# A change to a kernel

A Trainium2 kernel in raw Bass. Each change is traced through the code before it is run; then its result is given, and at the end why.

## The inputs

From the reference program:

~~~python
D_MODEL = 1024
BATCH = 1
SEQ = 512
DEPTH = 2
N_EVEN = (DEPTH + 1) // 2
N_ODD = DEPTH // 2
ALPHA = (2 * DEPTH) ** 0.25
BETA = (8 * DEPTH) ** -0.25
LN_EPS = 1e-5
MLSTM_HEADS = 4
RET_HEADS = 4
HEAD_DIM = D_MODEL // 8
MLSTM_W = MLSTM_HEADS * HEAD_DIM
RET_W = RET_HEADS * HEAD_DIM
CHUNK = 128
CONV_WIDTH = 4
IN0_SPLITS = (MLSTM_W, 2 * MLSTM_W, 3 * MLSTM_W, 4 * MLSTM_W,
              4 * MLSTM_W + MLSTM_HEADS, 4 * MLSTM_W + 2 * MLSTM_HEADS,
              4 * MLSTM_W + 2 * MLSTM_HEADS + RET_W,
              4 * MLSTM_W + 2 * MLSTM_HEADS + 2 * RET_W,
              4 * MLSTM_W + 2 * MLSTM_HEADS + 3 * RET_W)
IN0_COLS = 4 * MLSTM_W + 2 * MLSTM_HEADS + 4 * RET_W
DIL_HEADS = 8
DIL_DH = D_MODEL // 16
DIL_W = DIL_HEADS * DIL_DH
DIL_CONFIGS = ((128, 1), (512, 4), (2048, 16))
IN1_COLS = len(DIL_CONFIGS) * 3 * DIL_W
N_EXPERTS = 32
N_GROUPS = 4
EXPERTS_PER_GROUP = N_EXPERTS // N_GROUPS
TOP_K = 2
D_EXPERT = D_MODEL // 4
MOE_BLOCK = 128
def setup_inputs(seed: int = 0) -> dict:
    key = jax.random.key(seed)
    ks = jax.random.split(key, 18)
    f32 = jnp.float32
    def nrm(k, shape, scale):
        return jax.random.normal(k, shape, f32) * scale
    return {
        "x": nrm(ks[0], (BATCH, SEQ, D_MODEL), 1.0),
        "w_in_even": nrm(ks[1], (N_EVEN, D_MODEL, IN0_COLS), D_MODEL ** -0.5),
        "i_bias": nrm(ks[2], (N_EVEN, MLSTM_HEADS), 0.1),
        "f_bias": jnp.linspace(3.0, 6.0, MLSTM_HEADS)[None] + nrm(ks[3], (N_EVEN, MLSTM_HEADS), 0.1),
        "conv_w": nrm(ks[4], (N_EVEN, CONV_WIDTH, 2 * MLSTM_W), CONV_WIDTH ** -0.5),
        "conv_b": nrm(ks[5], (N_EVEN, 2 * MLSTM_W), 0.02),
        "mlstm_norm_g": 1.0 + nrm(ks[6], (N_EVEN, MLSTM_W), 0.02),
        "ret_norm_g": 1.0 + nrm(ks[7], (N_EVEN, RET_W), 0.02),
        "w_out_even": nrm(ks[8], (N_EVEN, MLSTM_W + RET_W, D_MODEL), (MLSTM_W + RET_W) ** -0.5 * BETA),
        "w_in_odd": nrm(ks[9], (N_ODD, D_MODEL, IN1_COLS), D_MODEL ** -0.5),
        "w_out_odd": nrm(ks[10], (N_ODD, DIL_W, D_MODEL), DIL_W ** -0.5 * BETA),
        "router_w": nrm(ks[11], (D_MODEL, N_EXPERTS), D_MODEL ** -0.5),
        "router_bias": nrm(ks[12], (N_EXPERTS,), 0.01),
        "w_gate": nrm(ks[13], (DEPTH, N_EXPERTS, D_MODEL, D_EXPERT), D_MODEL ** -0.5),
        "w_up": nrm(ks[14], (DEPTH, N_EXPERTS, D_MODEL, D_EXPERT), D_MODEL ** -0.5),
        "w_down": nrm(ks[15], (DEPTH, N_EXPERTS, D_EXPERT, D_MODEL), D_EXPERT ** -0.5 * BETA),
        "ln_g": 1.0 + nrm(ks[16], (DEPTH, 2, D_MODEL), 0.02),
        "ln_b": nrm(ks[17], (DEPTH, 2, D_MODEL), 0.02),
    }
def setup_inputs(seed=0):
    import zlib
    import numpy as np
    out = dict(_drawn_inputs(seed))
    spreads = {}
    factors = {'i_bias': 200.0, 'conv_b': 3.12, 'ret_norm_g': 3.468}
    for name, (base, spread) in spreads.items():
        noise = np.random.default_rng([zlib.crc32(name.encode()), seed]).standard_normal(out[name].shape)
        drawn = base * np.exp(spread * noise) if base else spread * noise
        out[name] = __import__('jax').numpy.asarray(drawn.astype(out[name].dtype))
    for name, factor in factors.items():
        out[name] = (out[name] * factor).astype(out[name].dtype)
    return out
~~~

## The kernel

This version passes the check below. Parts that the changes do not touch are left out, as marked.

~~~python
import concourse.bass as bass
from concourse import mybir
from contextlib import ExitStack, contextmanager
class Count:
    def __init__(self, eng, name="count"):
        self.eng, self.reg = eng, eng.alloc_register(name)
    def wait(self, sem, value, met):
        self.eng.reg_mov(self.reg, value)
        value = self.eng.snap(self.reg)
        self.eng.wait_ge(met, 1)
        self.eng.wait_ge(sem, value)
class Order:
    def __init__(self, eng, sem, count=None):
        self.eng, self.sem, self.n, self.loop = eng, sem, 0, None
        self.count = count or Count(eng)
    def __call__(self, ins, plain=False):
# ... lines 17 to 30 left out
def trunk(nc, x, w_in_even, i_bias, f_bias, conv_w, conv_b, mlstm_norm_g, ret_norm_g, w_out_even,
# ... lines 32 to 36 left out
    P = 128
    T, D = x.shape[1], x.shape[2]
    NT, KT = T // P, D // P
    HD = D // 8
    NH = 4
    VW = HD + 1
    DH = D // 16
    E, EG = w_gate.shape[1], 8
# ... lines 45 to 51 left out
    ALPHA = 4.0 ** 0.25
    EPS = 1e-5
    BIG = 1e30
    C = 512
# ... lines 56 to 62 left out
    with ctx:
        KB = 1024
        BASE = 20 * KB
        class Zone:
            def __init__(self, start, size):
                self.at, self.end = start, start + size
            def take(self, name, shape, dt):
                n = 1
                for s in shape[1:]:
                    n *= s
                n *= 2 if dt == bf16 else 4
                t = nc.alloc_sbuf_tensor_at(name, shape, dt, offset=self.at)
                self.at += (n + 31) // 32 * 32
# ... lines 76 to 81 stand in the diff
        mask = const.take("mask", [P, P], f32)
        near = const.take("near", [P, 2, 256], f32)
        before = const.take("before", [P, P], bf16)
        ones_bf = const.take("ones_bf", [P, P], bf16)
        rw = const.take("rw", [P, KT, E], f32)
        rb = const.take("rb", [P, E], f32)
        row128 = const.take("row128", [P, P], f32)
        thr = const.take("thr", [P, 8], f32)
        e64 = const.take("e64", [P, E], f32)
        dst_of = const.take("dst_of", [P, 2, NT], f32)
        lgam = const.take("lgam", [P, NH], f32)
        nslope = const.take("nslope", [P, 8], f32)
        cw = const.take("cw", [P, 8, 5], f32)
        gb = const.take("gb", [64, 1], f32)
        sel4 = const.take("sel4", [4, NH, P], f32)
        cwr = Zone(const.at, 4 * KB).take("cwr", [5, D], f32)
        lngb_z = Zone(const.at, 8 * KB)
        aoh = lngb_z.take("aoh", [P, 8, P], f32)
        bv = lngb_z.take("bv", [P, 8, NCOL], f32)
        eq = lngb_z.take("eq", [P, 8, NCOL], f32)
# ... lines 102 to 107 stand in the diff
        rstd = low.take("rstd", [P, 16], f32)
        nmr = low.take("nmr", [P, 16], f32)
        nwt = low.take("nwt", [P, 16], f32)
        one = const.take("one", [P, 1], f32)
        warm = const.take("warm", [1, 1], f32)
        h = Zone(BASE + 18 * KB, 16 * KB).take("h", [P, NT, D], f32)
        z = Zone(BASE + 18 * KB, 16 * KB)
        pt = [z.take(f"pt{i}", [P, 1280], f32) for i in range(2)]
        dd = [z.take("dd0", [P, 1280], f32), dd1]
        XZ = BASE + 34 * KB
        z = Zone(XZ, 32 * KB)
        xt_hi = z.take("xt_hi", [P, KT, T], f32r)
        xt_lo = z.take("xt_lo", [P, KT, T], f32r)
        z = Zone(XZ, 32 * KB)
# ... lines 122 to 128 left out
        wh = [z.take(f"wh{i}", [P, 4, C], f32r) for i in range(2)]
        wl = [z.take(f"wl{i}", [P, 4, C], f32r) for i in range(2)]
        z = Zone(R + 48 * KB, 90 * KB)
        zy = Zone(z.at, 32 * KB)
        ymt_hi = zy.take("ymt_hi", [P, NH, T], f32r)
        ymt_lo = zy.take("ymt_lo", [P, NH, T], f32r)
        yrt_hi = zy.take("yrt_hi", [P, NH, T], f32r)
        yrt_lo = zy.take("yrt_lo", [P, NH, T], f32r)
        qk = z.take("qk", [P, 2, 2, NH, T], f32)
        v = z.take("v", [P, 2, NT, NH, VW], f32)
        pads = Zone(z.at, 8 * KB)
        wif_hi = pads.take("wif_hi", [P, KT, P], f32r)
        wif_lo = pads.take("wif_lo", [P, KT, P], f32r)
        og = z.take("og", [P, 2, NT, NH * HD], f32)
        mb = z.take("mb", [P, NH, T], f32)
        rows = z.take("rows", [64, T], f32)
        mrow = z.take("mrow", [4, T], f32)
# ... lines 146 to 151 stand in the diff
        z = Zone(R + 48 * KB, 90 * KB)
        q3 = z.take("q3", [P, 3, 4, T], f32)
# ... lines 154 to 165 left out
        for i, at in enumerate((34, 82, 130)):
            z = Zone(BASE + at * KB, 48 * KB)
# ... lines 168 to 171 left out
        A = BASE + 178 * KB
        ht = Zone(A, 16 * KB).take("ht", [P, KT, T], f32)
# ... lines 174 to 190 left out
        aff = z.take("aff", [P, NT, E], f32)
# ... lines 192 to 216 left out
        z = Zone(20480 - 3 * KB, 3 * KB)
# ... lines 218 to 220 left out
        z = Zone(20480 - 3 * KB, 3 * KB)
        z = Zone(20480 - 3 * KB, 3 * KB)
        uc = z.take("uc", [P, NT, 64], f32)
        en = z.take("en", [P, NT, NH], f32)
        wif = z.take("wif", [P, KT, 8], f32)
        bank = [ctx.enter_context(nc.psum_tensor(f"bank{i}", [P, 512], f32)) for i in range(8)]
        y_rows = [nc.dram_tensor(f"y_rows{i}", [2 * T, D], f32).ap() for i in range(2)]
        h_rows = [nc.dram_tensor(f"h_rows{i}", [T, D], f32).ap() for i in range(2)]
        SR = 8 * DH + 16
        far = nc.dram_tensor("far_rows", [T, SR], f32).ap()
        def sem(name):
            return ctx.enter_context(nc.semaphore(name))
# ... lines 233 to 238 stand in the diff
        xt_ps, xt_h, xt_l = sem("xt_in_psum"), sem("xt_hi_ready"), sem("xt_lo_ready")
        raw_in = [sem("raw_in0"), sem("raw_in1")]
        w_hi, w_lo = sem("w_hi_ready"), sem("w_lo_ready")
        unit_done = sem("unit_done")
        ev_a, ev_d = sem("evacuated_act"), sem("evacuated_dve")
# ... lines 244 to 247 left out
        cw_ps, cw_sb = sem("conv_taps_in_psum"), sem("conv_taps_ready")
# ... lines 249 to 257 left out
        ln_out = [sem("ln_out_even_tiles"), sem("ln_out_odd_tiles")]
        rows_out, xg_clear = sem("h_rows_stored"), sem("xg_cleared")
        xg_in = [[sem(f"rows_gathered{l}{i}") for i in range(3)] for l in range(2)]
        rt_ps, rt_sb, lg_ps, aff_ready = (sem(s) for s in
            ("router_xt_in_psum", "router_xt_ready", "logits_in_psum", "affinities_ready"))
        oh_ready, cnt_ps, blk_ready, ab_ready, tb_ps, tb_ready = (sem(s) for s in
# ... lines 264 to 287 left out
        U_WOUT, U_ODD, U_ODDV, U_WOUT2 = 16, 20, 32, 38
# ... lines 289 to 292 left out
        def wait_ln(eng, n, t):
            eng.wait_ge(ln_out[t % 2], 2 * n + t // 2 + 1)
# ... lines 295 to 298 left out
        CHUNK_COL = (0, C, 3 * C, 2 * C, IN_QR, IN_QR + C, IN_QR + 2 * C, IN_QR + 3 * C)
        block = ctx.enter_context(nc.Block())
        @block.sync
        def _(sp):
            for t in range(NT):
                sp.dma_start(h[:, t, :], x[0, t * P:(t + 1) * P, :]).then_inc(x_in[t], 16)
            def load_unit(u, slot, w, row0, col):
# ... lines 306 to 316 stand in the diff
            def load_gate_up(l, s, experts):
                for b, e in enumerate(experts):
                    for i, w in enumerate((w_gate, w_up)):
                        sp.dma_start(wgu[s][:, b, i, :, :].rearrange("p k f -> p (k f)"),
                                     w[l][ds(e, 1)].rearrange("a (p k) f -> p (a k f)", p=P)).then_inc(wgu_in[l][s], 16)
            def load_down(l, s, experts):
                for b, e in enumerate(experts):
                    sp.dma_start(wd[s][:, b, :, :].rearrange("p k n -> p (k n)"),
                                 w_down[l][ds(e, 1)].rearrange("a (p k) n -> p (a k n)", p=P)).then_inc(wd_in[l][s], 16)
            def load_pair(l, s, experts, q=None):
                if q is not None:
                    sp.wait_ge(gu_done[l], q - 2)
                load_gate_up(l, s, experts)
                if q is not None:
                    sp.wait_ge(dn_done[l], q - 2)
                load_down(l, s, experts)
            def expert_weights(l):
                for q in range(3, NFIX):
                    sp.wait_ge(gu_done[l], q - 2)
                    load_gate_up(l, q % 3, (2 * q, 2 * q + 1))
                sp.wait_ge(blk_ready, l + 1)
                iters = sp.value_load(ni[0:1, 0:1], min_val=1, max_val=3)
                with sp.Fori(0, iters) as it:
                    for j in range(TRIP):
                        e = [sp.value_load(be[0:1, ds(2 * TRIP * it + (2 * j + b), 1)], min_val=0, max_val=E - 1)
                             for b in range(2)]
                        load_pair(l, (NFIX + j) % 3, e, TRIP * it + (NFIX + j))
            def load_y(l):
                sp.wait_ge(moe_done[l], 1)
                for t in range(NT):
                    sp.dma_start(y2[t][:, :], y_rows[l][2 * t * P:2 * (t + 1) * P, :]
                                 .rearrange("(p c) d -> p (c d)", c=2)).then_inc(y2_in[t], 16)
            for u in range(2 * 8):
                load_unit(u, u % 2, xe, u % 2 * 4 * P, slice(CHUNK_COL[u // 2], CHUNK_COL[u // 2] + C))
            for u in range(4):
                half, c = u // 2, u % 2
                if u == 3:
# ... lines 354 to 360 stand in the diff
            sp.wait_ge(w_lo, U_ODD + 2)
            load_down(0, 0, (0, 1))
            sp.wait_ge(unit_done, U_ODD + 2)
            load_pair(0, 1, (2, 3))
            load_pair(0, 2, (4, 5))
            load_ln(1)
            expert_weights(0)
            load_y(0)
            with sp.Fori(0, 3) as g:
                for i in range(2):
                    for half in range(2):
                        load_unit(4 * g + (U_ODD + 2 * i + half), half, xo, half * 4 * P,
                                  ds(g * (3 * C) + i * C, C))
            for g in range(3):
                for half in range(2):
                    load_unit(U_ODDV + 2 * g + half, half, xo, half * 4 * P,
# ... lines 377 to 383 stand in the diff
                sp.dma_start(farv[:, :, 2 * DH * hp:2 * DH * (hp + 1)],
                             q3[:, 1, hp, :].rearrange("p (a c) -> p a c", a=NT)).then_inc(far_out, 16)
            sp.dma_start(farv[:, :, 8 * DH:8 * DH + 8], ms[:, 1, :, :]).then_inc(far_out, 16)
            sp.dma_start(farv[:, :, 8 * DH + 8:], dn[:, 1, :, :]).then_inc(far_out, 16)
            sp.wait_ge(far_out, 6 * 16)
            fart = far.rearrange("(t p) c -> p t c", p=P)
            sp.dma_start(me[:, :, :], fart[:, :, 8 * DH:]).then_inc(far_in, 16)
            sp.dma_start(q3[:, 2, :, :], fart[:, :, 0:8 * DH]).then_inc(far_in, 16)
            sp.wait_ge(yo_ready, 4)
            load_pair(1, 2, (4, 5))
            sp.wait_ge(unit_done, U_WOUT2 + 2 + 2)
            load_pair(1, 0, (0, 1))
            load_pair(1, 1, (2, 3))
            load_ln(3)
            expert_weights(1)
            load_y(1)
            for t in range(NT):
                wait_ln(sp, 3, t)
                sp.dma_start(out[0, t * P:(t + 1) * P, :], h[:, t, :]).then_inc(out_stored, 16)
            sp.wait_ge(out_stored, 16 * NT)
        @block.gpsimd
        def _(pool):
# ... lines 406 to 410 left out
            link(pool.memset(ident[:, :], 0.0))
            pool.affine_select(out=ident[:, :], in_=ident[:, :], compare_op=ALU.not_equal, fill=1.0,
# ... lines 413 to 459 left out
            pool.dma_start(gb[0:4, :], i_bias.rearrange("a h -> h a")).then_inc(gb_in, 16)
            pool.dma_start(gb[32:36, :], f_bias.rearrange("a h -> h a")).then_inc(gb_in, 16)
# ... lines 462 to 467 stand in the diff
                if n == 0:
                    pool.wait_ge(mb_sb, 2)
# ... lines 470 to 472 left out
                pool.tensor_tensor(mbd[:, :, :], mb[:, n, :].rearrange("p (j t) -> p j t", t=P),
                                   mask[:, None, :].to_broadcast([P, NT, P]), ALU.add).then_inc(mbd_ready, 1)
            def dispatch(l):
                def scatter(par, at):
                    pool.indirect_dma_start(
                        out=y_rows[l], out_offset=bass.IndirectOffsetOnAxis(ap=at, axis=0),
                        in_=yt[par][:, :], in_offset=None,
                        bounds_check=2 * T - 1, oob_is_err=False).then_inc(y_out[l][par], 16)
                def gather(s, at):
                    pool.indirect_dma_start(
                        out=xg[s][:, :], out_offset=None, in_=h_rows[l],
# ... lines 484 to 489 stand in the diff
                pool.wait_ge(rows_out, 16 * NT * (l + 1))
                pool.wait_ge(tb_ready, l + 1)
# ... lines 492 to 521 left out
            pool.wait_ge(ev_d, 19 + 2)
# ... lines 523 to 552 left out
        def _(act):
            link = Order(act, act_o)
            act.sem_inc(ev_a, 2 + 8)
            def split_xt(base, tiles):
                for k in tiles:
                    act.wait_ge(xt_ps, base + k + 1)
                    act.activation(xt_hi[:, k, :], bank[k][:, :], ACT.Copy).then_inc(xt_h, 1)
            def split_unit(u, slot):
                act.wait_ge(raw_in[slot], u * 8 + (16 - 8 * slot) if not isinstance(u, int)
                            else 16 * (u // 2 + 1))
                act.wait_ge(unit_done, u + 1)
                act.activation(wh[slot][:, :, :], raw[slot][:, :, :], ACT.Copy).then_inc(w_hi, 1)
            def evacuate(c, dsts, scale=1.0):
                act.wait_ge(unit_done, 2 * c + 4)
# ... lines 567 to 575 left out
            act.activation(wif_hi[:, :, 32:36], wif[:, :, 4:8], ACT.Copy).then_inc(gate_hi, 1)
            def bank_ready(c, i):
                if i < 3:
                    act.wait_ge(bank_done, 3 * c + i + 1)
                else:
                    act.wait_ge(unit_done, 2 * c + 4)
# ... lines 582 to 613 left out
            def y_turned(n):
                act.wait_ge(xt_ps, KT + n + 1)
                dst = (yrt_hi if n >= NH else ymt_hi)[:, n % NH, :]
                act.activation(dst, bank[4 + n % NH][:, :], ACT.Copy).then_inc(xt_h, 1)
# ... lines 618 to 622 left out
            act.activation(ex[:, :], ex[:, :], ACT.Ln, bias=one[0:4, 0:1]).then_inc(gate_ln, 1)
# ... lines 624 to 657 left out
                y_turned(n)
            keep_bank(6, 0)
# ... lines 660 to 668 stand in the diff
            for n in range(NH, 2 * NH):
                y_turned(n)
# ... lines 671 to 689 stand in the diff
                    if not isinstance(q, int) or q:
                        act.wait_ge(gu_done[l], q)
                    act.activation(xgt[:, 0:4, :], bank[0][:, :].rearrange("p (k t) -> p k t", k=4),
                                   ACT.Copy).then_inc(xgt_a[l], 1)
                def pair(q, par, first):
                    act.wait_ge(gu_done[l], q + 1)
                    if not first:
                        act.wait_ge(hh_ready[l], q)
                    act.activation(sg[:, :], bank[2][:, 0:F], ACT.Silu).then_inc(sg_ready[l], 1)
                    keep_rows(q + 1)
                    act.wait_ge(ht_tr[l], q + 1)
                    if not first:
                        act.wait_ge(dn_done[l], q)
                    act.activation(htt[:, :, :], bank[4][:, 0:2 * P].rearrange("p (k t) -> p k t", t=P),
                                   ACT.Copy).then_inc(ht_sb[l], 1)
                    act.wait_ge(dn_done[l], q + 1)
                def keep_y(par):
                    act.activation(yt[par][:, 0:512], bank[5][:, :], ACT.Copy).then_inc(ya_ready[l], 1)
# ... lines 708 to 751 left out
            def exps(hp, k):
                lay = k % 2
                act.wait_ge(nm_ready, 4 * hp + (k + 1))
                for t in range(NT):
                    cols = slice(P, 256) if (lay == 0 and t == 0) else slice(0, 256)
                    ins = act.activation(sc[lay][:, t, cols], sc[lay][:, t, cols], ACT.Exp,
                                         bias=nm[lay][:, t:t + 1],
                                         accum_out=dn[:, lay, t, ds(2 * hp + k // 2, 1)])
                ins.then_inc(p_ready, 1)
            def keep_weights(hp, k):
# ... lines 762 to 764 left out
                lo = P if lay == 0 else 0
                act.activation(ptt[lay][:, 0:2, :].rearrange("p a c -> p (a c)")[:, lo:512],
                               bank[4][:, lo:512], ACT.Copy).then_inc(pta, 1)
# ... lines 768 to 781 left out
            experts(1)
        @block.vector
# ... lines 784 to 790 stand in the diff
                    dve.wait_ge(xt_h, base + k + 1)
                    dve.tensor_tensor(xt_lo[:, k, :], bank[k][:, :], xt_hi[:, k, :], ALU.subtract)\
                       .then_inc(xt_l, 1)
            def split_unit(u, slot):
                dve.wait_ge(w_hi, u + 1)
                dve.tensor_tensor(wl[slot][:, :, :], raw[slot][:, :, :], wh[slot][:, :, :], ALU.subtract)\
                   .then_inc(w_lo, 1)
            def evacuate(c, dsts, scale=None):
                dve.wait_ge(unit_done, 2 * c + 4)
                for dst, src in dsts:
# ... lines 801 to 808 stand in the diff
                    link(dve.scalar_tensor_tensor(w, y, -0.5, y, ALU.mult, ALU.mult))
                    link(dve.tensor_tensor(w, w, s, ALU.mult))
                    link(dve.scalar_tensor_tensor(y, w, 1.5, y, ALU.add, ALU.mult))
            def near_terms():
# ... lines 813 to 817 left out
                link(dve.scalar_tensor_tensor(rest, rest, -4.0, quarter, ALU.mult, ALU.add))
                dve.scalar_tensor_tensor(near[:, 1, P:2 * P], rest, BIG, near[:, 1, P:2 * P], ALU.mult, ALU.add)\
# ... lines 820 to 848 left out
            def bank_ready(c, i):
                if i < 3:
                    dve.wait_ge(bank_done, 3 * c + i + 1)
                else:
                    dve.wait_ge(unit_done, 2 * c + 4)
# ... lines 854 to 909 left out
            def centre_retention(n):
# ... lines 911 to 915 left out
                for t in range(NT):
                    ins = dve.bn_aggr(mvr[:, NT * hd + t, :], stat[:, t, :])
# ... lines 918 to 922 left out
            def gate_retention(hd):
                for t in range(NT):
                    g = og[:, 1, t, hd * HD:(hd + 1) * HD]
                    ins = dve.scalar_tensor_tensor(g, v[:, 0, t, hd, 0:HD], rstd[:, NT * hd + t:NT * hd + t + 1], g,
                                                   ALU.mult, ALU.mult)
                ins.then_inc(y_done, 1)
            def y_turned(n):
                dve.wait_ge(xt_h, KT + n + 1)
                hi, lo = (yrt_hi, yrt_lo) if n >= NH else (ymt_hi, ymt_lo)
                dve.tensor_tensor(lo[:, n % NH, :], bank[4 + n % NH][:, :], hi[:, n % NH, :], ALU.subtract)\
# ... lines 933 to 938 stand in the diff
            split_unit(3, 1)
            gate_rows()
# ... lines 941 to 990 left out
            rsqrt(mvr[:, :, 1], 4 * NT)
# ... lines 992 to 998 left out
                y_turned(n)
            split_unit(18, 0)
# ... lines 1001 to 1022 stand in the diff
                    dve.scalar_tensor_tensor(h[:, t, :], h[:, t, :], rstd[:, t:t + 1], lngb[:, 1, :],
                                             ALU.mult, ALU.add).then_inc(ln_out[t % 2], 1)
            def route(l):
# ... lines 1026 to 1028 left out
                dve.wait_ge(rw_in, 32)
                link(dve.tensor_tensor(sel[:, :, :], aff[:, :, :], rb[:, None, :].to_broadcast([P, NT, E]), ALU.add))
                for t in range(NT):
                    for g in range(E // EG):
                        ins = dve.max(m8g[:, t, g, :], sel[:, t, EG * g:EG * (g + 1)])
                link(ins)
                link(dve.tensor_tensor(gs[:, :, 0:4], m8g[:, :, :, 0], m8g[:, :, :, 1], ALU.add))
# ... lines 1036 to 1059 left out
                dve.tensor_tensor(ohs[:, :, :], oh[:, 0, :, :], oh[:, 1, :, :], ALU.add).then_inc(oh_ready, 1)
# ... lines 1061 to 1099 left out
                dve.tensor_scalar(tok[:, :], td[:, :], 1, None, ALU.arith_shift_right).then_inc(tb_ready, 1)
# ... lines 1101 to 1107 left out
                dve.tensor_tensor(ni[0:1, 0:1], nif[0:1, 0:1], nif[0:1, 1:2], ALU.add).then_inc(blk_ready, 1)
            def experts(l):
                def keep_rows(q):
                    dve.wait_ge(xg_tr[l], q + 1)
                    if not isinstance(q, int) or q:
                        dve.wait_ge(gu_done[l], q)
                    dve.tensor_copy(xgt[:, 4:8, :], bank[1][:, :].rearrange("p (k t) -> p k t", k=4))\
                       .then_inc(xgt_d[l], 1)
# ... lines 1116 to 1122 left out
                def keep_y(par):
                    dve.tensor_copy(yt[par][:, 512:D], bank[6][:, :]).then_inc(yd_ready[l], 1)
# ... lines 1125 to 1142 left out
            def add_experts(l):
                dve.wait_ge(h_scaled, l + 1)
                for t in range(NT):
                    dve.wait_ge(y2_in[t], 16 * (l + 1))
                    for c in range(2):
                        link(dve.scalar_tensor_tensor(h[:, t, :], y2[t][:, c * D:(c + 1) * D], ga[:, c, t:t + 1],
                                                      h[:, t, :], ALU.mult, ALU.add))
                    for s in range(2):
                        ins = tile_stats(t, s)
# ... lines 1152 to 1160 stand in the diff
            layer_norm(1)
            for u in range(2):
                split_xt(16, range(4 * u, 4 * u + 4))
                split_unit(U_ODD + u, u)
            def odd_evac(c, st, dst, src_of, scale=None):
                evacuate(c, [(dst(b), src_of(bank[st + b][:, :])) for b in (2, 3)], scale)
            def q_scale(i):
                return None if i else DH ** -0.5
            for i, t in enumerate((q3, k3)):
                split_unit(U_ODD + 2 * i + 2, 0)
                odd_evac(10 + i, 4 * i, lambda b: t[:, 0, b, :], lambda s: s, q_scale(i))
                split_unit(U_ODD + 2 * i + 3, 1)
            with dve.Fori(1, 3) as g:
                for i, t in enumerate((q3, k3)):
                    split_unit(4 * g + (U_ODD + 2 * i + 2), 0)
# ... lines 1176 to 1183 left out
            dve.wait_ge(unit_done, U_WOUT2 + 2)
            dve.memset(qz[0][64:P, :, :], 0.0)
            dve.memset(qz[1][0:64, :, :], 0.0)
            dve.wait_ge(ev_d, 19 + 2)
            dve.wait_ge(ev_a, 17 + 2)
            dve.tensor_copy(qz[0][0:64, :, :], q3[0:64, :, 0, :]).then_inc(qz_ready, 1)
            def biased(hp, k):
# ... lines 1191 to 1197 left out
                for t in range(NT):
                    c = slice(P, 256) if (lay == 0 and t == 0) else slice(0, 256)
                    bk = bank[2 * lay + t // 2][:, 256 * (t % 2):256 * (t % 2) + 256]
                    ins = dve.tensor_tensor_reduce(out=sc[lay][:, t, c], in0=bk[:, c], in1=bh[k // 2 % 2][:, lay, c],
                                                   scale=1.0, scalar=-3.0e38, op0=ALU.add, op1=ALU.max,
# ... lines 1203 to 1240 left out
            link(dve.tensor_tensor(dsum[:, :, :], dsum[:, :, :], mx[:, :, :], ALU.add))
# ... lines 1242 to 1250 left out
            for hp in range(4):
                dve.wait_ge(far_scaled, hp + 1)
# ... lines 1253 to 1261 stand in the diff
            layer_norm(3)
        @block.tensor
        def _(pe):
            pe.sem_inc(unit_done, 2)
            pe.sem_inc(s2_ready, 2)
            pe.sem_inc(o2_ready, 2)
            def keep_warm(n, b=7):
                for _ in range(n):
                    pe.matmul(bank[b][:, :], ident[:, :], dist[:, :], start=True, stop=True)
            def transpose_tiles(nk, src):
                for k in range(nk):
                    for t in range(NT):
                        ins = pe.transpose(bank[k][:, t * P:(t + 1) * P], src(k, t), ident[:, :])
                    ins.then_inc(xt_ps, 1)
            def unit(u, slot, half, out_of, x_cols=None, nk=8, xt_from=None):
                pe.wait_ge(w_lo, u + 3)
                if xt_from is not None:
                    pe.wait_ge(xt_l, xt_from + min(4 * (half + 1), nk))
                for i in range(4):
                    for kk in range(4):
                        k = 4 * half + kk
                        for n, (xp, wp) in enumerate(((xt_hi, wh), (xt_hi, wl), (xt_lo, wh))):
                            if x_cols is None:
                                a, b = wp[slot][:, kk, i * P:(i + 1) * P], xp[:, k, :]
                            else:
                                a, b = x_cols(xp, k, i), wp[slot][:, kk, :]
                            ins = pe.matmul(out_of(i), a, b, start=(k == 0 and n == 0),
                                            stop=(k == nk - 1 and n == 2))
                ins.then_inc(unit_done, 1)
            def in_order(xp, k, i):
# ... lines 1292 to 1294 left out
            def chunk(c, a, u, st, x_cols=None, xt_from=None):
                pe.wait_ge(ev_d, c + 1)
                if a is not None:
                    pe.wait_ge(ev_a, a + 1)
                for half in range(2):
                    unit(u + half, half, half, lambda i: bank[st + i][:, :], x_cols, xt_from=xt_from)
            pe.wait_ge(ident_ready, 1)
            for t in range(NT):
                pe.wait_ge(x_in[t], 16)
                for k in range(KT):
                    ins = pe.transpose(bank[k][:, t * P:(t + 1) * P], h[:, t, k * P:(k + 1) * P], ident[:, :])
                    if t == NT - 1:
                        ins.then_inc(xt_ps, 1)
            def taps():
                pe.wait_ge(cw_in, 32)
# ... lines 1310 to 1316 stand in the diff
                    for n, (xp, wp) in enumerate(((xt_hi, wif_hi), (xt_hi, wif_lo), (xt_lo, wif_hi))):
                        ins = pe.matmul(bank[7][:, :], wp[:, k, :], xp[:, k, :], start=(k == 0 and n == 0),
                                        stop=(k == KT - 1 and n == 2))
# ... lines 1320 to 1325 left out
            def u_cols():
                pe.wait_ge(mb_sb, 2)
                for t in range(NT):
                    ins = pe.transpose(bank[4][:, 64 * t:64 * t + 64], rows[:, t * P:(t + 1) * P], ident[0:64, 0:64])
                ins.then_inc(uc_ps, 1)
            def even_part(u, tiles):
                c, half, slot = u // 2, u % 2, u % 2
                if tiles[0] == 0:
                    pe.wait_ge(w_lo, u + 3)
                    if c == 0:
                        pe.wait_ge(xt_l, 4 * (half + 1))
                for i in tiles:
                    if half == 0 and c:
                        pe.wait_ge(kept[i], c)
                    for kk in range(4):
                        k = 4 * half + kk
                        for n, (xp, wp) in enumerate(((xt_hi, wh), (xt_hi, wl), (xt_lo, wh))):
                            if c in (2, 3, 6, 7):
                                a, b = xp[:, k, i * P:(i + 1) * P], wp[slot][:, kk, :]
                            else:
                                a, b = wp[slot][:, kk, i * P:(i + 1) * P], xp[:, k, :]
                            ins = pe.matmul(bank[i][:, :], a, b, start=(k == 0 and n == 0), stop=(k == 7 and n == 2))
                    if half and i < 3:
# ... lines 1349 to 1371 stand in the diff
                    pe.wait_ge(silu_done, 5 + n)
                    if n:
# ... lines 1374 to 1376 left out
                if n == NH:
                    pe.wait_ge(xt_l, KT + NH)
# ... lines 1379 to 1406 left out
            first, last, whole = range(0, 2), range(2, 4), range(4)
# ... lines 1408 to 1436 left out
            even_part(14, first)
# ... lines 1438 to 1442 left out
            even_part(15, first)
            mix(7)
            even_part(15, last)
            out_part(0, first)
            y_turn(4)
            y_turn(5)
# ... lines 1449 to 1479 stand in the diff
                                        ohs[:, s, :], start=(s == 0), stop=(s == t))
                for s in range(NT):
                    ins = pe.matmul(bank[5][:, P:P + E], ones_bf[:, :], ohs[:, s, :],
                                    start=(s == 0), stop=(s == NT - 1))
                ins.then_inc(cnt_ps, 1)
            def experts(l):
# ... lines 1486 to 1490 left out
                keep_warm(5)
# ... lines 1492 to 1516 left out
                def down(q, s, first):
                    pe.wait_ge(ht_sb[l], q + 1)
                    if first:
                        pe.wait_ge(tb_ready, l + 1)
# ... lines 1521 to 1569 left out
            pe.wait_ge(ev_d, 19 + 2)
# ... lines 1571 to 1627 left out
            for hp in range(4):
                pe.wait_ge(yo_ready, hp + 1)
                for t in range(NT):
# ... lines 1631 to 1638 stand in the diff
        "w_in_odd", "w_out_odd", "router_w", "router_bias", "w_gate", "w_up", "w_down", "ln_g", "ln_b"]
def kernel(**inputs):
    import numpy as _np
# ... lines 1642 to 1654 left out
~~~

## The check

Each version is built for the chip and then run in the instruction-level simulator with its race detector on. The run must end, and the outputs must be finite and agree with the reference within bounds. A version can fail by a data race, a semaphore race, a deadlock, NaN or inf, wrong values, a read of memory that it has not written, or a refusal by the build. The simulator fills memory that was never written with NaN and refuses most reads of bytes that still belong to an earlier tile.

## Change 1, to the kernel above

~~~diff
--- before.py
+++ after.py
@@ -76,6 +76,7 @@
                 assert self.at <= self.end, name
                 return t
         low = Zone(BASE - 4 * KB, KB)
+        lnt = low.take("lnt", [P, 2, 2, KT], f32)
         const = Zone(BASE, 18 * KB)
         ident = const.take("ident", [P, P], f32)
         dist = const.take("dist", [P, T], f32)
@@ -102,6 +103,8 @@
         lngb_z = Zone(const.at, 8 * KB)
         dd1 = lngb_z.take("dd1", [P, 1280], f32)
         mbd = lngb_z.take("mbd", [P, NT, P], f32)
+        nrm_z = Zone(const.at, 8 * KB)
+        nrm = [nrm_z.take(f"nrm{i}", [P, D], f32) for i in range(2)]
         lngb = const.take("lngb", [P, 2, D], f32)
         stat = const.take("stat", [P, 8, 6], f32)
         mv = const.take("mv", [P, 8, 2], f32)
@@ -146,6 +149,7 @@
         zf = z.take("zf", [4, T], f32)
         ex = z.take("ex", [4, T], f32)
         gn = z.take("gn", [P, 2, NH * HD], f32)
+        lnrow = Zone(z.at, KB).take("lnrow", [4 * KT, P], f32)
         hm = z.take("hm", [P, NT, HD], f32)
         mvr = z.take("mvr", [P, 4 * NT, 2], f32)
         jdiff = z.take("jdiff", [P, P], i32)
@@ -233,6 +237,9 @@
         x_in = [sem(f"x_in{t}") for t in range(NT)]
         gate_in, cw_in, gb_in, gn_in, rw_in = (sem(s) for s in
             ("gate_in", "cw_in", "gb_in", "gn_in", "rw_in"))
+        lnt_in, lnt_ready = sem("ln_rows_in"), sem("ln_columns_ready")
+        tile_out, stat_ready, n_ready, hb_ps = (sem(s) for s in
+            ("out_tiles_done", "ln_stats_ready", "normed_ready", "h_rows_in_psum"))
         ident_ready, gates_read = sem("ident_ready"), sem("gate_rows_read")
         ln_in = sem("ln_in")
         consts = sem("consts_ready")
@@ -306,11 +313,7 @@
                 sp.wait_ge(w_lo, u + 1)
                 sp.dma_start(raw[slot][:, :, :], unit_src(w, row0, col)).then_inc(raw_in[slot], 16)
             def load_ln(n):
-                if n % 2:
-                    sp.wait_ge(tb_ready, n // 2 + 1)
-                elif n:
-                    for t in (2, 3):
-                        wait_ln(sp, n - 1, t)
+                sp.wait_ge(tb_ready, n // 2 + 1)
                 for i, w in enumerate((ln_g, ln_b)):
                     sp.dma_start(lngb[:, i, :], w[n // 2, n % 2:n % 2 + 1, :].to_broadcast([P, D]))\
                       .then_inc(ln_in, 16)
@@ -354,7 +357,6 @@
                     sp.wait_ge(o_ready, 8)
                     for t in range(NT):
                         sp.dma_start(h[:, t, :], x[0, t * P:(t + 1) * P, :]).then_inc(x_in[t], 16)
-                    load_ln(0)
                 load_unit(U_WOUT + u, c, woe, half * 4 * P, slice(c * C, (c + 1) * C))
             sp.wait_ge(unit_done, U_WOUT + 2)
             load_gate_up(0, 0, (0, 1))
@@ -377,7 +379,6 @@
                               slice(3 * C * g + 2 * C, 3 * C * (g + 1)))
             for c in range(2):
                 load_unit(U_WOUT2 + c, c, woo, 0, slice(c * C, (c + 1) * C))
-            load_ln(2)
             farv = far.rearrange("(j a) c -> j a c", a=4)
             for hp in range(4):
                 sp.wait_ge(oe_ready, 4 * hp + 4 + 2)
@@ -462,6 +463,10 @@
             pool.dma_start(rw[:, :, :], router_w.rearrange("(k p) e -> p k e", p=P)).then_inc(rw_in, 16)
             pool.dma_start(rb[:, :], router_bias.rearrange("(a e) -> a e", a=1).to_broadcast([P, E]))\
                 .then_inc(rw_in, 16)
+            for l in range(2):
+                for i, w in enumerate((ln_g, ln_b)):
+                    pool.dma_start(lnrow[KT * (2 * l + i):KT * (2 * l + i + 1), :],
+                                   w[l, 0:1, :].rearrange("a (k p) -> (a k) p", p=P)).then_inc(lnt_in, 16)
             pool.dma_start(gn[:, 0, :], mlstm_norm_g.to_broadcast([P, NH * HD])).then_inc(gn_in, 16)
             pool.dma_start(gn[:, 1, :], ret_norm_g.to_broadcast([P, NH * HD])).then_inc(gn_in, 16)
             for n in range(NH):
@@ -484,6 +489,7 @@
                         in_offset=bass.IndirectOffsetOnAxis(ap=at, axis=0),
                         bounds_check=T - 1, oob_is_err=False).then_inc(xg_in[l][s], 16)
                 pool.wait_ge(aff_ready, l + 1)
+                wait_ln(pool, 2 * l, 3)
                 for s in range(3):
                     pool.memset(xg[s][:, :], 0.0).then_inc(xg_clear, 1)
                 pool.wait_ge(xg_clear, 3 * l + 3)
@@ -660,9 +666,9 @@
             keep_bank(6, 1)
             split_unit(15, 1)
             decays(5)
-            split_unit(16, 0)
             decays(6)
             decays(7)
+            split_unit(16, 0)
             for i in range(4):
                 keep_bank(7, i)
             split_unit(17, 1)
@@ -671,19 +677,43 @@
             split_unit(18, 0)
             split_unit(19, 1)
             def router(l):
-                act.activation(warm[:, :], one[0:1, 0:1], ACT.Sigmoid)
-                for t in range(NT):
+                def normalise(t):
+                    act.wait_ge(stat_ready, 3 * l + (1 if t < 2 else t))
+                    if t >= 2:
+                        act.wait_ge(rt_ps, NT * l + t - 1)
+                    act.activation(nrm[t % 2][:, :], h[:, t, :], ACT.Identity, scale=rstd[:, t:t + 1],
+                                   bias=nmr[:, 8 + t:9 + t]).then_inc(n_ready, 1)
+                def keep_turned(t):
                     act.wait_ge(rt_ps, NT * l + t + 1)
-                    for b in range(2):
-                        ins = act.activation(ht[:, 4 * b:4 * b + 4, t * P:(t + 1) * P],
-                                             bank[2 * (t % 2) + b][:, :].rearrange("p (k t) -> p k t", t=P),
-                                             ACT.Copy)
+                    for k in range(KT):
+                        ins = act.activation(ht[:, k, t * P:(t + 1) * P],
+                                             bank[t + k // 4 * 4][:, k % 4 * P:(k % 4 + 1) * P], ACT.Identity,
+                                             scale=lnt[:, l, 0, k:k + 1], bias=lnt[:, l, 1, k:k + 1])
                     ins.then_inc(rt_sb, 1)
+                def keep_rows(t):
+                    act.wait_ge(hb_ps, NT * l + t + 1)
+                    for c in range(2):
+                        ins = act.activation(h[:, t, c * C:(c + 1) * C], bank[4 * c + t][:, :], ACT.Copy)
+                    ins.then_inc(ln_out[t % 2], 1)
                     wait_ln(act, 2 * l, t)
                     act.dma_start(h_rows[l][t * P:(t + 1) * P, :], h[:, t, :]).then_inc(rows_out, 16)
+                act.activation(warm[:, :], one[0:1, 0:1], ACT.Sigmoid)
+                act.wait_ge(lnt_ready, 1)
+                normalise(0)
+                normalise(1)
+                keep_turned(0)
+                keep_rows(0)
+                keep_turned(1)
+                normalise(2)
+                keep_rows(1)
+                keep_turned(2)
+                normalise(3)
+                keep_rows(2)
+                keep_turned(3)
                 act.wait_ge(lg_ps, l + 1)
-                act.activation(aff[:, :, :], bank[4][:, 0:NT * E].rearrange("p (t e) -> p t e", e=E),
+                act.activation(aff[:, :, :], bank[0][:, 0:NT * E].rearrange("p (t e) -> p t e", e=E),
                                ACT.Sigmoid).then_inc(aff_ready, 1)
+                keep_rows(3)
             def experts(l):
                 def keep_rows(q):
                     act.wait_ge(xg_tr[l], q + 1)
@@ -784,7 +814,7 @@
         def _(dve):
             link = Order(dve, dve_o)
             dve.sem_inc(w_lo, 2)
-            dve.sem_inc(ev_d, 2 + 8)
+            dve.sem_inc(ev_d, 2 + 8 + 2)
             dve.sem_inc(oe_ready, 2)
             def split_xt(base, tiles):
                 for k in tiles:
@@ -801,8 +831,8 @@
                     ins = (dve.tensor_scalar(dst, src, scale, None, ALU.mult) if scale
                            else dve.tensor_copy(dst, src))
                 ins.then_inc(ev_d, 1)
-            def rsqrt(var, n):
-                y, w, s = rstd[:, 0:n], nwt[:, 0:n], nmr[:, 0:n]
+            def rsqrt(var, n, at=0):
+                y, w, s = rstd[:, at:at + n], nwt[:, at:at + n], nmr[:, at:at + n]
                 link(dve.tensor_scalar(s, var, EPS, None, ALU.add))
                 link(dve.tensor_scalar(y.bitcast(i32), s.bitcast(i32), -0.5, 1597463007.0, ALU.mult, ALU.add))
                 for _ in range(3):
@@ -933,6 +963,8 @@
                    .then_inc(xt_l, 1)
             split_unit(2, 0)
             dve.wait_ge(cw_ps, 1)
+            dve.tensor_copy(lnt[:, :, :, :].rearrange("p l i k -> p (l i k)"), bank[6][:, 64:64 + 4 * KT])\
+               .then_inc(lnt_ready, 1)
             link(dve.tensor_copy(cw[:, :, :], bank[6][:, 0:40].rearrange("p (k c) -> p k c", c=5)))
             for i in range(NH):
                 convolve(0, i)
@@ -1001,22 +1033,36 @@
             split_unit(19, 1)
             def tile_stats(t, s):
                 return dve.bn_stats(stat[:, 2 * t + s, :], h[:, t, s * C:(s + 1) * C])
-            def residual(chunk, units, st, half):
-                dve.wait_ge(unit_done, units + 2)
-                for t in range(NT):
-                    hs = h[:, t, half * C:(half + 1) * C]
-                    ins = dve.scalar_tensor_tensor(hs, hs, ALPHA, bank[st + t][:, :], ALU.mult, ALU.add)
-                ins.then_inc(ev_d, 1)
-                dve.wait_ge(ev_d, chunk + 1 + 2)
-                for t in range(NT):
-                    ins = tile_stats(t, half)
-                link(ins)
+            def out_norm(l):
+                def add_and_count(t):
+                    if t < 3:
+                        dve.wait_ge(tile_out, 3 * l + t + 1)
+                    else:
+                        dve.wait_ge(unit_done, (U_WOUT2 if l else U_WOUT + 2) + 4)
+                    for c in range(2):
+                        hs = h[:, t, c * C:(c + 1) * C]
+                        ins = dve.scalar_tensor_tensor(hs, hs, ALPHA, bank[4 * c + t][:, :], ALU.mult, ALU.add)
+                    link(ins)
+                    for s in range(2):
+                        ins = tile_stats(t, s)
+                    link(ins)
+                    link(dve.bn_aggr(mv[:, t, :], stat[:, 2 * t:2 * t + 2, :]))
+                def scale_of(at, n):
+                    rsqrt(mv[:, at:at + n, 1], n, at)
+                    dve.scalar_tensor_tensor(nmr[:, 8 + at:8 + at + n], mv[:, at:at + n, 0], -1.0, rstd[:, at:at + n],
+                                             ALU.mult, ALU.mult).then_inc(stat_ready, 1)
+                add_and_count(0)
+                add_and_count(1)
+                scale_of(0, 2)
+                for t in (2, 3):
+                    add_and_count(t)
+                    scale_of(t, 1)
             def layer_norm(n):
                 for t in range(NT):
                     ins = dve.bn_aggr(mv[:, t, :], stat[:, 2 * t:2 * t + 2, :])
                 link(ins)
                 rsqrt(mv[:, 0:NT, 1], NT)
-                dve.wait_ge(ln_in, 32 * (n + 1))
+                dve.wait_ge(ln_in, 32 * (n // 2 + 1))
                 for t in range(NT):
                     link(dve.scalar_tensor_tensor(h[:, t, :], h[:, t, :], mv[:, t, 0:1], lngb[:, 0, :],
                                                   ALU.subtract, ALU.mult))
@@ -1152,9 +1198,7 @@
                 link(ins)
             for t in range(NT):
                 dve.wait_ge(x_in[t], 32)
-            residual(8, U_WOUT + 3, 0, 0)
-            residual(9, U_WOUT + 4, 4, 1)
-            layer_norm(0)
+            out_norm(0)
             route(0)
             experts(0)
             add_experts(0)
@@ -1253,9 +1297,7 @@
                 o2 = q3[:, 2, :, 2 * DH * hp:2 * DH * (hp + 1)].rearrange("p t (u c) -> p t u c", u=2)
                 dve.tensor_tensor(near_out(hp), near_out(hp), o2, ALU.add).then_inc(yo_ready, 1)
             split_xt(24, range(4))
-            residual(19, U_WOUT2 + 1, 4, 0)
-            residual(20, U_WOUT2 + 2, 0, 1)
-            layer_norm(2)
+            out_norm(1)
             route(1)
             experts(1)
             add_experts(1)
@@ -1310,7 +1352,8 @@
                 pe.wait_ge(xt_l, KT)
                 for k in range(8):
                     ins = pe.transpose(bank[6][:, 5 * k:5 * k + 5], cwr[0:5, k * P:(k + 1) * P], ident[0:5, 0:5])
-                ins.then_inc(cw_ps, 1)
+                pe.wait_ge(lnt_in, 4 * 16)
+                pe.transpose(bank[6][:, 64:64 + 4 * KT], lnrow[:, :], ident[0:4 * KT, 0:4 * KT]).then_inc(cw_ps, 1)
             def gates():
                 pe.wait_ge(gate_lo, 1)
                 for k in range(KT):
@@ -1349,23 +1392,76 @@
                         ins.then_inc(bank_done, 1)
                 if tiles[-1] == 3:
                     ins.then_inc(unit_done, 1)
-            def out_part(u, tiles):
-                half, c = u // 2, u % 2
-                hi, lo = ((ymt_hi, ymt_lo), (yrt_hi, yrt_lo))[half]
+            def out_part(c, tiles):
                 if tiles[0] == 0:
-                    pe.wait_ge(w_lo, U_WOUT + u + 3)
-                    pe.wait_ge(xt_l, KT + NH * (1 + half))
+                    pe.wait_ge(w_lo, U_WOUT + c + 3)
+                    pe.wait_ge(xt_l, KT + NH)
                 for i in tiles:
-                    if u == 0:
+                    if c == 0:
                         pe.wait_ge(kept[i], 8)
-                    if u == 1:
+                    else:
                         pe.wait_ge(xt_l, KT + NH + i + 1)
                     for kk in range(4):
-                        for n, (yp, wp) in enumerate(((hi, wh), (hi, wl), (lo, wh))):
+                        for n, (yp, wp) in enumerate(((ymt_hi, wh), (ymt_hi, wl), (ymt_lo, wh))):
                             ins = pe.matmul(bank[4 * c + i][:, :], yp[:, kk, i * P:(i + 1) * P], wp[c][:, kk, :],
-                                            start=(half == 0 and kk == 0 and n == 0), stop=(half == 1 and kk == 3 and n == 2))
+                                            start=(kk == 0 and n == 0), stop=False)
                 if tiles[-1] == 3:
                     ins.then_inc(unit_done, 1)
+            def out_tile(hi, lo, t, c, first):
+                for kk in range(4):
+                    for n, (yp, wp) in enumerate(((hi, wh), (hi, wl), (lo, wh))):
+                        ins = pe.matmul(bank[4 * c + t][:, :], yp[:, kk, t * P:(t + 1) * P], wp[c][:, kk, :],
+                                        start=(first and kk == 0 and n == 0), stop=(kk == 3 and n == 2))
+                if t == 3:
+                    ins.then_inc(unit_done, 1)
+                elif c:
+                    ins.then_inc(tile_out, 1)
+            def turn_normed(l, t):
+                pe.wait_ge(n_ready, NT * l + t + 1)
+                for k in range(KT):
+                    ins = pe.transpose(bank[t + k // 4 * 4][:, k % 4 * P:(k % 4 + 1) * P],
+                                       nrm[t % 2][:, k * P:(k + 1) * P], ident[:, :])
+                ins.then_inc(rt_ps, 1)
+            def turn_back(l, t):
+                pe.wait_ge(rt_sb, NT * l + t + 1)
+                for k in range(KT):
+                    ins = pe.transpose(bank[t + k // 4 * 4][:, k % 4 * P:(k % 4 + 1) * P],
+                                       ht[:, k, t * P:(t + 1) * P], ident[:, :])
+                ins.then_inc(hb_ps, 1)
+            def logits(l, t):
+                pe.wait_ge(rt_sb, NT * l + t + 1)
+                if t == 0:
+                    wait_ln(pe, 2 * l, 0)
+                for k in range(KT):
+                    ins = pe.matmul(bank[0][:, t * E:(t + 1) * E], ht[:, k, t * P:(t + 1) * P], rw[:, k, :],
+                                    start=(k == 0), stop=(k == KT - 1))
+                return ins
+            def out_and_logits(l, hi, lo, u, first):
+                def tile(t, c):
+                    out_tile(hi, lo, t, c, first)
+                pe.wait_ge(rw_in, 32)
+                pe.wait_ge(w_lo, u + 3)
+                tile(0, 0)
+                tile(1, 0)
+                pe.wait_ge(w_lo, u + 4)
+                tile(0, 1)
+                tile(1, 1)
+                tile(2, 0)
+                tile(2, 1)
+                turn_normed(l, 0)
+                tile(3, 0)
+                turn_back(l, 0)
+                tile(3, 1)
+                turn_normed(l, 1)
+                logits(l, 0)
+                turn_back(l, 1)
+                logits(l, 1)
+                turn_normed(l, 2)
+                turn_back(l, 2)
+                logits(l, 2)
+                turn_normed(l, 3)
+                logits(l, 3).then_inc(lg_ps, 1)
+                turn_back(l, 3)
             def scores(n):
                 j, hd = n // NH, n % NH
                 if n < NH:
@@ -1449,31 +1545,14 @@
             out_part(0, last)
             y_turn(6)
             y_turn(7)
-            for u in (1, 2, 3):
-                out_part(u, whole)
+            out_part(1, whole)
+            pe.wait_ge(xt_l, KT + 2 * NH)
+            out_and_logits(0, yrt_hi, yrt_lo, U_WOUT + 2, False)
             def router(l):
-                pe.wait_ge(rw_in, 32)
-                def logits(t):
-                    pe.wait_ge(rt_sb, NT * l + t + 1)
-                    for k in range(KT):
-                        ins = pe.matmul(bank[4][:, t * E:(t + 1) * E], ht[:, k, t * P:(t + 1) * P], rw[:, k, :],
-                                        start=(k == 0), stop=(k == KT - 1))
-                    return ins
-                pe.wait_ge(ev_d, (20 if l else 9) + 2)
-                keep_warm(12, 7 if l else 3)
-                for t in range(NT):
-                    wait_ln(pe, 2 * l, t)
-                    if t >= 2:
-                        pe.wait_ge(rt_sb, NT * l + t - 1)
-                    for k in range(KT):
-                        ins = pe.transpose(bank[2 * (t % 2) + k // 4][:, (k % 4) * P:(k % 4 + 1) * P],
-                                           h[:, t, k * P:(k + 1) * P], ident[:, :])
-                    ins.then_inc(rt_ps, 1)
-                    if t:
-                        logits(t - 1)
-                logits(NT - 1).then_inc(lg_ps, 1)
-                keep_warm(8)
+                wait_ln(pe, 2 * l, 1)
+                keep_warm(8, 1)
                 pe.wait_ge(oh_ready, l + 1)
+                wait_ln(pe, 2 * l, 3)
                 for t in range(NT):
                     for s in range(t + 1):
                         ins = pe.matmul(bank[5][:, t * E:(t + 1) * E], (before if s == t else ones_bf)[:, :],
@@ -1631,8 +1710,7 @@
                     ins = pe.transpose(bank[hp][:, t * P:(t + 1) * P], q3[:, 0, hp, t * P:(t + 1) * P], ident[:, :])
                 ins.then_inc(xt_ps, 1)
             pe.wait_ge(xt_l, 3 * KT + 4)
-            for c in range(2):
-                unit(U_WOUT2 + c, c, 0, lambda i: bank[4 * (1 - c) + i][:, :], in_order, nk=4)
+            out_and_logits(1, xt_hi, xt_lo, U_WOUT2, True)
             router(1)
             experts(1)
 _INS = ["x", "w_in_even", "i_bias", "f_bias", "conv_w", "conv_b", "mlstm_norm_g", "ret_norm_g", "w_out_even",
~~~

### Trace

1. The hunks, in order.
   - `lnt` [128,2,2,8] f32, 128 bytes, goes into `low`. `nrm[0..1]`, 2 x 4 KiB, is laid over `lngb`. `lnrow` [32,128] is laid over the start of `hm`.
   - New semaphores: `lnt_in, lnt_ready, tile_out, stat_ready, n_ready, hb_ps`.
   - `load_ln` always waits `tb_ready`; `load_ln(0)` and `load_ln(2)` are gone.
   - Pool gets four DMAs into `lnrow` and a `wait_ln(pool, 2 * l, 3)`.
   - Act's `split_unit(16, 0)` moves after `decays(7)`. Its `router` is rewritten.
   - DVE: initial `ev_d` rises by 2, `rsqrt` gets an offset, `lnt` is copied from bank 6, and `out_norm` replaces `residual` and `layer_norm(0/2)`. The `ln_in` count changes.
   - PE: an extra transpose in `taps`, a new `out_part`, `out_and_logits`, a shortened `router`.

2. Rows to columns. Pool writes rows 8(2l+i)..+8 of `lnrow` with `w[l, 0:1, :]` split as (k p), so l=0 fills rows 0-15 and l=1 rows 16-31. PE waits `lnt_in` for 4*16 = 64, the full total, so no partial count can meet it. The transpose gives column 8(2l+i)+k in bank 6 columns 64-95, which matches "p l i k". The taps use columns 0-39, so the two are disjoint. `cw_ps` now sits on the last transpose, and PE finishes matmuls in program order, so one count covers both. `lnt_ready` is raised by the copy and act waits for 1. Is `hm` written before this transpose? The writers of `hm` are left out; its per-head results need `convolve`, which follows DVE's `cw_ps` wait.

3. The `nrm` overlay. Its neighbours in the same 8 KiB are `dd1`, `mbd`, `aoh`, `bv`, `eq`, `lngb`. Layer 0: act writes `nrm[0]` after `stat_ready` 1, which follows DVE's whole even phase and PE's `tile_out` 2. Layer 1: the last readers of `lngb` are in DVE's `layer_norm(1)`, before `out_norm(1)`. `aoh` in `route` comes after affinities, hence after `lg_ps`, hence after `turn_normed(l, 3)`, the last reader of `nrm`. `load_ln(1)` waits `tb_ready` 1 and `load_ln(3)` waits 2. `layer_norm` waits 32*(n//2+1) = 32, then 64, matching two 16-counts per load. Closed.

4. Counts of `unit_done`. It starts at 2, and 16 even units bring 18. `out_part(0)` gives 19 and `out_part(1)` 20; tile (3,0) gives 21 and (3,1) 22. DVE waits 16+2+4 = 22 for t=3. Act's `split_unit(18)` waits 19 and 19 waits 20, so neither overwrites weights still in use. PE waits `w_lo` 21 before slot 0 and 22 before slot 1. Layer 1: 40, then 41 and 42; DVE waits 38+4 = 42, and sp's `U_WOUT2 + 2 + 2` is 42 too.

5. `tile_out` rises on c=1, t<3: tiles 0, 1, 2 give 1, 2, 3. DVE waits 3l+t+1. `stat_ready` rises three times a layer; act waits 3l+1 for t=0 and 1, 3l+2, 3l+3. Matches. Scratch `nmr[at]` uses columns 0-3 and the biases columns 8-11 of 16, so DVE's work on tiles 2 and 3 does not touch what act reads for tiles 0 and 1.

6. `ev_d`. It now starts at 12. The two layer 0 residuals formerly brought 10 to 12; nine odd chunks then bring 21, the value of the `19 + 2` waits. Could `chunk(10)` waiting 11 and `chunk(11)` waiting 12 pass too early? Both stand after `experts(0)` in PE's order, and the residual reads those counts covered precede `stat_ready`, then `n_ready`, which PE has already waited on. Closed.

7. Accumulation flags. Layer 0: `out_part(c)` starts banks 4c+i, with nothing else starting there before `out_tile(..., first=False)`; `y_turn(4..7)` uses banks 4-7 before `out_part(1)`, which waits `xt_l` KT+NH+i+1 per bank. Layer 1 starts afresh in `out_tile`, after `xt_l` 28, when DVE has read the turned banks 0-3; banks 4-7 were formerly written first under the same wait. The logits are four complete groups in disjoint columns of bank 0. A later start clears bits, not data, as the Trainium skill's PSUM page states, and no earlier group is still open. Harmless.

8. Banks t and t+4, tile by tile. PE writes the product, DVE adds and counts, act normalises (`n_ready`), PE turns (`rt_ps`), act scales (`rt_sb`), PE turns back (`hb_ps`), act copies to `h` (`ln_out`). Each handoff has its wait. `logits(l,0)` writes bank 0 after `wait_ln(pe, 2 * l, 0)`, so after act read banks 0 and 4. Engines never meet in one bank unordered. `keep_warm(8, 1)` follows `wait_ln` for tile 1. Banks 5 and 7 are rewritten after `wait_ln` for tile 3, and bank 0 after `oh_ready`, which follows the affinities.

9. Can act and PE block each other? PE: turn0, (3,0), back0, (3,1), turn1, logits0, back1, logits1, turn2, back2, logits2, turn3, logits3, back3. Act: norm0, norm1, turned0, rows0, turned1, norm2, rows1, turned2, norm3, rows2, turned3, affinities, rows3. rows0 needs back0, which needs turned0. logits0 needs rows0, and back1 needs turned1. norm3 needs `stat_ready` 3, which needs tile (3,1), issued early. Affinities need logits3, which precedes back3. norm2 overwrites `nrm[0]` only after `rt_ps` 1, norm3 `nrm[1]` after 2. Every edge points backwards; no cycle.

10. Values. `(-mean)*rstd` as bias and `rstd` as scale give the normed row. Gain and bias are per partition once turned: `lnt[:, l, 0/1, k]` for d = 128k+p. Turning back puts k in columns 128k of tile t; c=0 takes bank t, c=1 bank t+4. `ln_out` gets one count per tile, so the 2n + t//2 + 1 formula holds in all four norms. The `h` stores follow act's own `wait_ln`.

11. `ht` now has a later reader: `turn_back(l, 3)` runs beyond `aff_ready`. Pool's memsets of `xg` gained `wait_ln(pool, 2 * l, 3)`, which follows that read. Whether DVE's `route` temporaries or `aff` share bytes with `ht` depends on zone lines left out. In expert work act's own writes come after its `keep_rows(3)`. Early writing of `ht` while tiles (3,0) and (3,1) run: they read `yrt` or `xt` and `wh`/`wl`, in zones below A. The scaling of `h` behind `h_scaled` is on lines left out.

12. The moved `split_unit(16, 0)`. It waits `unit_done` 17, from unit 14. Could DVE wait for `w_hi` 17 before freeing something `decays(7)` needs? With two `dd` and two `pt` buffers, `decays(7)` needs only head 5's work. DVE's lines there are left out; nothing printed shows a cycle. Space: `low` grows by 128 bytes of 1024, and its total cannot be formed.

13. Weighing. All printed counts, banks and flags agree in both layers. The riskiest new access is `turn_back(l, 3)` reading `ht` after the affinities; Pool's `wait_ln(pool, 2 * l, 3)` closes it for `xg`. What is left is hidden placement of `route`'s buffers and the DVE order around unit 16. The forecast is a pass.

Verdict before the run: it passes the check (chance of passing: 82 in 100).

### Result

The version passed the check. It also gave the right result on a Trainium2 chip.

## Why change 1 passed

A near version failed with a data race:

~~~text
RaceCondition: Single-core race (core 0)
WRITE(xg0_147) without proper synchronization with prior op READ(ht_146) which is PE instruction #1266, but this WRITE is only synchronized with PE instructions through #1265.
Prior Instruction I-6855 :  PE Matmult wait:S[router_xt_ready]>=4 out=[dt.float32@bank3_set:[[512, 128], [1, 128]]] in=[dt.float32@ident_50_set:[[128, 128], [1, 128]], dt.float32@ht_146_set+384:[[4096, 128], [1, 128]]] start_tensor_calc=True stop_tensor_calc=True is_transpose=True tile_size=(128, 128) tile_position=(0, 0) 
[cut]
~~~

From that version to this one:

~~~diff
--- before.py
+++ after.py
@@ -363,5 +363,5 @@
             sp.wait_ge(w_lo, U_ODD + 2)
             load_down(0, 0, (0, 1))
-            sp.wait_ge(tile_out, NT)
+            sp.wait_ge(unit_done, U_ODD + 2)
             load_pair(0, 1, (2, 3))
             load_pair(0, 2, (4, 5))
@@ -393,5 +393,5 @@
             sp.wait_ge(yo_ready, 4)
             load_pair(1, 2, (4, 5))
-            sp.wait_ge(tile_out, 2 * NT)
+            sp.wait_ge(unit_done, U_WOUT2 + 2 + 2)
             load_pair(1, 0, (0, 1))
             load_pair(1, 1, (2, 3))
@@ -490,4 +490,5 @@
                         bounds_check=T - 1, oob_is_err=False).then_inc(xg_in[l][s], 16)
                 pool.wait_ge(aff_ready, l + 1)
+                wait_ln(pool, 2 * l, 3)
                 for s in range(3):
                     pool.memset(xg[s][:, :], 0.0).then_inc(xg_clear, 1)
@@ -1035,5 +1036,8 @@
             def out_norm(l):
                 def add_and_count(t):
-                    dve.wait_ge(tile_out, NT * l + t + 1)
+                    if t < 3:
+                        dve.wait_ge(tile_out, 3 * l + t + 1)
+                    else:
+                        dve.wait_ge(unit_done, (U_WOUT2 if l else U_WOUT + 2) + 4)
                     for c in range(2):
                         hs = h[:, t, c * C:(c + 1) * C]
@@ -1409,8 +1413,8 @@
                         ins = pe.matmul(bank[4 * c + t][:, :], yp[:, kk, t * P:(t + 1) * P], wp[c][:, kk, :],
                                         start=(first and kk == 0 and n == 0), stop=(kk == 3 and n == 2))
-                if c:
+                if t == 3:
+                    ins.then_inc(unit_done, 1)
+                elif c:
                     ins.then_inc(tile_out, 1)
-                elif t == 3:
-                    ins.then_inc(unit_done, 1)
             def turn_normed(l, t):
                 pe.wait_ge(n_ready, NT * l + t + 1)
~~~

The weakest place is the new last read of `ht`. PE's `turn_back(l, 3)` is issued after `logits(l, 3).then_inc(lg_ps, 1)`, so act can raise `aff_ready` while the transposes back are still to run. Pool's `dispatch` starts on `aff_ready` and clears `xg`.

The near version shows that the bytes are shared. Its message sets WRITE(xg0_147) against READ(ht_146) by PE instruction #1266, which waits `S[router_xt_ready]>=4` and writes `bank3`. That is the first transpose of `turn_back(0, 3)`, at k = 0 and element 3*128 = 384 of `ht`. The order reached only #1265, very likely the last logits matmul, which raises `lg_ps`.

The line that keeps it right is `wait_ln(pool, 2 * l, 3)`. It waits `ln_out[1]` for 4l+2, so for 2 and then 6. Tile 3's count comes from act's `keep_rows(3)`, which waits `hb_ps` 4l+4, raised by the last transpose of `turn_back(l, 3)`. Pool therefore writes after all eight reads.

The rule comes from the message and the code: a wait covers another engine's work only up to the instruction that raised the count. The other differing hunks move counts between `tile_out` and `unit_done` and do not touch this pair.

The trace in hindsight. The forecast was right. Step 11 decided it: it found that `turn_back(l, 3)` runs "beyond `aff_ready`" and that Pool's new wait follows that read; step 13 ranked it as the riskiest access. The near version's message confirms both.

Step 3's list of neighbours is incomplete: `cwr` is also laid at the same `const.at`. Its printed readers are the transposes in `taps`, which `cw_ps` covers long before act writes `nrm`, so the step's conclusion stands. Recounted: `unit_done` 19, 20, 21, 22 and 40, 41, 42; `stat_ready` three a layer; `ev_d` 12 + 9 = 21; `lnt_in` 64.

Among the steps resting on left-out lines: 2 (writers of `hm`), 6 (the arguments of the odd `chunk` calls), 11 (the placement of R, `aff` and `route`'s buffers) and 12 (DVE's order around unit 16, and head 5's work). The pass settles these doubts for the simulator; the correct chip run agrees.

To carry over. When a change adds a read of a buffer after the instruction whose semaphore released its bytes, find every engine that reuses those bytes on the old signal, and check that each now waits for a count raised by or after the new last read.
